# A change to a kernel

A Trainium2 kernel in raw Bass. Each change is traced through the code before it is run; then its result is given, and at the end why.

## The inputs

From the reference program:

~~~python
D_MODEL = 1024
BATCH = 1
SEQ = 512
DEPTH = 2
N_AB_LAYERS = (DEPTH + 1) // 2
N_C_LAYERS = DEPTH // 2
M_HEADS = 4
M_QK_DIM = 64
M_V_DIM = 128
M_CHUNK = 64
GATE_SOFTCAP = 15.0
G_HEADS = 4
G_K_DIM = 128
G_V_DIM = 128
G_CHUNK = 64
SHORT_CONV = 4
C_HEADS = 8
C_K_DIM = D_MODEL // C_HEADS
C_V_DIM = D_MODEL // C_HEADS
C_CHUNK = 32
D_FF = 2816
FFN_CONV = 3
EPS = 1e-6
M_QK = M_HEADS * M_QK_DIM
M_V = M_HEADS * M_V_DIM
G_QK = G_HEADS * G_K_DIM
G_V = G_HEADS * G_V_DIM
AB_SPLITS = (M_QK, M_QK, M_V, M_V, M_HEADS, M_HEADS, G_QK, G_QK, G_V, G_V, G_HEADS, G_HEADS)
AB_SPLIT_IDX = tuple(int(s) for s in np.cumsum(AB_SPLITS)[:-1])
AB_IN = sum(AB_SPLITS)
AB_MIX = M_V + G_V
C_K_TOTAL = C_HEADS * C_K_DIM
C_MIX = C_HEADS * C_V_DIM
C_IN = 2 * C_K_TOTAL + 2 * C_MIX
DEPTH_2 = 1
CHUNK = 64
HEAD_DIM = 64
POOL_WINDOWS = (2, 4, 8, 16)
POOL_WIDTH = D_MODEL // 4
POOL_GROUP = POOL_WIDTH // len(POOL_WINDOWS)
DSA_WIDTH = 3 * D_MODEL // 8
FOX_WIDTH = 3 * D_MODEL // 8
def setup_inputs(seed=0):
    out = dict(first_inputs(seed))
    for name, value in second_inputs(seed + 1).items():
        if name != "x":
            out[name + "_2"] = value
    return out
def setup_inputs(seed=0):
    import zlib
    import numpy as np
    out = dict(_drawn_inputs(seed))
    spreads = {}
    factors = {'norm_g_2': 8.0, 'pool_scale_2': 4.994, 'fox_bf_2': 3.394, 'final_g_2': 2.8}
    for name, (base, spread) in spreads.items():
        noise = np.random.default_rng([zlib.crc32(name.encode()), seed]).standard_normal(out[name].shape)
        drawn = base * np.exp(spread * noise) if base else spread * noise
        out[name] = __import__('jax').numpy.asarray(drawn.astype(out[name].dtype))
    for name, factor in factors.items():
        out[name] = (out[name] * factor).astype(out[name].dtype)
    return out
~~~

## The kernel

This version passes the check below. Parts that the changes do not touch are left out, as marked.

~~~python
from contextlib import ExitStack
import numpy as np
import concourse.bass as bass
from concourse import mybir
from concourse.alu_op_type import AluOpType as ALU
F32 = mybir.dt.float32
F32R = mybir.dt.float32r
U32 = mybir.dt.uint32
ACT = mybir.ActivationFunctionType
AX = mybir.AxisListType.X
P = 128
T = 512
NT = T // P
D = 1024
KD = D // P
FF = 2816
KF = FF // P
EPS = 1e-6
# ... lines 19 to 25 stand in the diff
    CST[_n] = (_at, _w)
    _at += _w
NCST = _at
# ... lines 29 to 42 left out
    def link(self, ins):
        self.n += 1
        ins.then_inc(self.sem, 1)
        self.eng.wait_ge(self.sem, self.base + self.n)
# ... lines 47 to 49 left out
        before, per_step = self.enter
# ... lines 51 to 57 left out
class Core:
    def __init__(self, nc, a):
# ... lines 60 to 68 left out
        self.sq = sb("sq", [P, 2, T], F32)
        self.rstd = sb("rstd", [P, T], F32)
        self.cst = sb("cst_sb", [P, NCST], F32)
        self.col = sb("col_sb", [P, NCOL], F32)
# ... lines 73 to 82 left out
        self.ps = [nc.alloc_psum_tensor(f"bank{i}", [P, T], F32) for i in range(8)]
# ... lines 84 to 107 left out
        high, low = self.ws[s]
# ... lines 109 to 119 left out
    def count(self, slots, split=0, uncounted=0):
# ... lines 121 to 130 left out
    def project(self, out, j, ready=None, first=0, last=KD):
        for m in range(first, last):
            if ready:
                ready(m)
            s = slice(m * P, (m + 1) * P)
            ins = self.product(out, [x[:, s] for x in self.ws[j]], [x[:, m, :] for x in (self.uh, self.ul)], m == 0, m == KD - 1)
        return ins
    def turn(self, out, x):
        for c in range(NT):
            s = slice(c * P, (c + 1) * P)
            ins = self.nc.tensor.transpose(out[:, s], x[:, s], self.c("ident"))
        return ins
# ... lines 143 to 152 left out
    def c(self, name, lo=0, hi=None):
        at, w = CST[name]
        return self.cst[:, at + lo:at + (w if hi is None else hi)]
# ... lines 156 to 158 left out
class Opening:
    def __init__(self, k, tag, gain, slots, turns, tile, product, extra=0, later=False, early=None):
        self.early = early
        self.k, self.gain, self.slots, self.turns, self.tile, self.product, self.extra, self.later = k, gain, slots, turns, tile, product, extra, later
# ... lines 163 to 167 left out
    def high(self, act, m, lo=0, hi=T):
        k = self.k
        k.nc.scalar.activation(k.uh[:, m, lo:hi], k.x[:, m, lo:hi], ACT.Copy, scale=self.gain(m)).then_inc(self.u_high, 1)
    def low(self, dve, m):
        k = self.k
        dve.wait_ge(self.u_high, m + 1 + self.extra)
        k.nc.vector.scalar_tensor_tensor(k.ul[:, m, :], k.x[:, m, :], self.gain(m), k.uh[:, m, :].bitcast(F32), ALU.mult, ALU.subtract).then_inc(self.u_low, 1)
    def square(self, act, m, out):
        k = self.k
        k.nc.scalar.activation(out, k.x[:, m, :], ACT.Square).then_inc(self.squared, 1)
    def gather(self, dve, square, first=1, last=KD):
# ... lines 179 to 207 left out
    def project(self, pe, groups, ones=None):
        k = self.k
        for ms, js in groups:
            for m in ms:
                if m <= self.extra:
                    parts = 1 + self.extra if m == 0 else 1
# ... lines 214 to 343 left out
class KTiles:
# ... lines 345 to 348 left out
        self.pairs, self.split = tiles // 2, k.split
# ... lines 350 to 357 left out
        ins = k.product(k.ps[m][:, :], [x[:, m * P:(m + 1) * P] for x in k.ws[2 + s]], [x[:, :] for x in self.sp2[s]], start, stop)
# ... lines 359 to 364 left out
    def multiply(self, pe, free):
        k, last = self.k, self.tiles - 2
# ... lines 367 to 393 left out
        high, low = self.sp2[s]
        one = lambda x: x.rearrange("p (a t) -> p a t", a=1)
        self.k.nc.vector.tensor_tensor(one(low[:, :]), self.src_tiles[:, bass.ds(n, 1), :], one(high[:, :]).bitcast(F32), ALU.subtract).then_inc(self.src_split, 1)
    def high(self, act):
        k = self.k
        with act.Fori(1, self.pairs) as i:
            for s in range(2):
                k.wait_product(act, 2 * i + s - 2)
                k.split_high(act, 2 + s, i)
                self.src(act, 2 * i + s, s)
    def low(self, dve):
        k = self.k
        with dve.Fori(1, self.pairs) as i:
            for s in range(2):
                k.split_low(dve, 2 + s, 2 * i + s)
                self.rest(dve, 2 * i + s, s)
    def count(self, split):
        self.k.count({2: self.pairs, 3: self.pairs}, split=split, uncounted=2)
class Halves:
    def __init__(self, k, tag, weights, order, heads, ahead=(), own=()):
        self.k, self.weights, self.order, self.ahead = k, weights, order, ahead
# ... lines 415 to 423 left out
    def turn(self, n):
        return n + 2 if n == 7 and self.ahead else n
# ... lines 426 to 435 left out
        high, low = k.ws[s]
# ... lines 437 to 440 left out
    def high(self, act, j):
        k = self.k
        k.nc.scalar.activation(self.u[j][0], k.y[:, self.order[j], :], ACT.Copy).then_inc(self.src_high, 1)
    def low(self, dve, j):
        k = self.k
        dve.wait_ge(self.src_high, j + 1)
        k.nc.vector.tensor_tensor(self.u[j][1], k.y[:, self.order[j], :], self.u[j][0].bitcast(F32), ALU.subtract).then_inc(self.src_split, 1)
# ... lines 448 to 452 left out
        ins = k.product(k.ps[m][:, :], [x[:, c:c + P] for x in k.ws[s]], self.u[j], j == 0, j == KD - 1)
# ... lines 454 to 462 left out
def half_out(k, tag, half, gain_post, gain_next, reload=()):
# ... lines 464 to 469 left out
    parts = [slice(0, T // 2), slice(T // 2, T)]
    def square(m):
        return mx[:, m + 2, :] if 2 <= m < 6 else k.sq[:, m % 2, :]
# ... lines 473 to 567 left out
def half_last(k, half, gain):
# ... lines 569 to 574 left out
    square = lambda m: k.y[:, m, :]
    total = lambda m: k.x[:, m, :] if m < kept else k.ps[m][:, :]
    order = [m for pair in zip(range(kept, KD), list(range(kept)) + [None] * KD) for m in pair if m is not None]
# ... lines 578 to 631 left out
def ffn(k, tag, layer, gain_next, ahead):
# ... lines 633 to 653 left out
    parts = [slice(0, T // 2), slice(T // 2, T)]
# ... lines 655 to 659 left out
    def square(m):
        return mx[:, m + 2, :] if 2 <= m < 6 else k.sq[:, m % 2, :]
    with nc.Block() as block:
# ... lines 663 to 716 left out
        def _(act):
            k.go(first)
            def high(i, s):
                k.wait_product(act, 4 * i + s - 4)
                k.split_high(act, s, i)
            def step(i):
                start, after, last = (isinstance(i, int) and i == x for x in (0, 1, n - 1))
# ... lines 724 to 785 left out
        def _(dve):
            k.go(first)
            ch = Chain(dve, chained)
            def step(i):
                start, after, last = (isinstance(i, int) and i == x for x in (0, 1, n - 1))
# ... lines 791 to 869 left out
def hgrn2(k, weights, half):
# ... lines 871 to 873 left out
    H = HC
    scale = P ** -0.5
# ... lines 876 to 882 left out
    S = sb("c_S", [P, NT - 1, P], F32)
# ... lines 884 to 889 left out
     o_done, osb_ready, osq_ready, nrm_done, rs_ready, y_ready, ch_act, ch_dve) = (sem("c_" + s) for s in (
         "f_taken q_taken g_taken raw_ready v_turned v_ready f_clamped sig_ready ft_ready logf_ready q_ready gate_ready g_ready "
         "kdf_ready e_ready kd_ready qd_ready tr_done kdt_ready kv_done s_ready diff_ready lexp_ready x_ready lv_done at_done "
         "o_done osb_ready osq_ready nrm_done rs_ready y_ready ch_act ch_dve").split())
# ... lines 894 to 905 left out
    def rows(b):
        return P - b if b >= 16 else P
# ... lines 908 to 913 left out
    with nc.Block() as block:
# ... lines 915 to 928 left out
        def _(pe):
            early_products = [(j, m) for j in range(KD - 1) for m in range(4)]
            def project(h, lo, hi):
# ... lines 932 to 940 left out
            def mix(lo, hi):
# ... lines 942 to 1020 left out
        def _(act):
            ch = Chain(act, ch_act)
            def high(h, s):
                k.wait_product(act, 4 * h + s - 4)
                k.split_high(act, s, h)
# ... lines 1026 to 1039 left out
            def silu_gate(h):
                act.wait_ge(g_taken, h + 1)
                if h:
                    act.wait_ge(y_ready, h)
                nc.scalar.activation(gate[:, :], graw[:, :], ACT.Silu).then_inc(gate_ready, 1)
# ... lines 1045 to 1168 left out
        def _(dve):
# ... lines 1170 to 1178 left out
            def low(h, s):
                k.split_low(dve, s, 4 * h + s)
            def take(h, s, out, done):
                k.wait_product(dve, 4 * h + s)
                bank = b_o if h == 1 and s == 0 else k.ps[s]
                nc.vector.tensor_tensor(out[:, :], bank[:, :], k.rn[:, :], ALU.mult).then_inc(done, 1)
# ... lines 1185 to 1196 left out
            def keys(h):
# ... lines 1198 to 1208 left out
                ch.link(nc.vector.tensor_tensor_scan(G[:, :], k.c("reset"), logf[:, :], 0.0, ALU.mult, ALU.add))
# ... lines 1210 to 1224 left out
            def diagonal(h):
                take(h, 3, vraw, raw_ready)
                dve.wait_ge(lv_done, 8 * h + 1)
                nc.vector.tensor_tensor(chunks(at), chunks(b_x0), mask("ident", 0), ALU.mult).then_inc(at_done, 1)
            def state(h):
                dve.wait_ge(e_ready, h + 1)
                dve.wait_ge(kv_done, h + 1)
                ch.link(nc.vector.tensor_copy(S[:, 0, :], b_kv[:, 0:P]))
                ch.link(nc.vector.scalar_tensor_tensor(S[:, 1, :], S[:, 0, :], E[:, 2 * P - 1:2 * P], b_kv[:, P:2 * P], ALU.mult, ALU.add))
                nc.vector.scalar_tensor_tensor(S[:, 2, :], S[:, 1, :], E[:, 3 * P - 1:3 * P], b_kv[:, 2 * P:3 * P], ALU.mult, ALU.add).then_inc(s_ready, 1)
            def out(h):
                dve.wait_ge(osb_ready, h + 1)
                dve.wait_ge(gate_ready, h + 1)
                ch.link(nc.vector.tensor_tensor(gate[:, :], gate[:, :], osb[:, :], ALU.mult))
                dve.wait_ge(rs_ready, h + 1)
                nc.vector.scalar_tensor_tensor(k.y[:, h, :], gate[:, :], k.p("cnorm", h), k.rstd[:, :], ALU.mult, ALU.mult).then_inc(y_ready, 1)
# ... lines 1241 to 1299 left out
HA = 4
CAP = 15.0
@phase
def mlstm(k, weights, ahead):
# ... lines 1304 to 1306 left out
    H = HA
# ... lines 1308 to 1310 left out
    A = sb("decay_rate", [HA, 1], F32)
# ... lines 1312 to 1314 left out
    rows = nc.dram_tensor("row_scratch", (3 * HA, T), F32).ap()
# ... lines 1316 to 1326 left out
    b0, b1, b2, b3, b4, b5, b6, b7 = k.ps
# ... lines 1328 to 1334 left out
     d_masked, st_done, wt_ready, num_done, den_taken, squared, tot_ready, on_scaled, o_turned, y_ready, ch_act, ch_dve, ch_pool) = (sem("m_" + s) for s in (
         "qk_taken og_taken v_taken v_turned v_ready v_ones tapped convolved qk_ready og_clamped og_ready m_spread bcm_ready arg_ready d_ready "
         "d_masked st_done wt_ready num_done den_taken squared tot_ready on_scaled o_turned y_ready ch_act ch_dve ch_pool").split())
    def cs(c):
        return slice(c * P, (c + 1) * P)
# ... lines 1340 to 1345 left out
    with nc.Block() as block:
# ... lines 1347 to 1371 left out
        def _(pe):
            def project(h, s, lo=0, hi=KD):
# ... lines 1374 to 1396 left out
                return nc.tensor.matmul(bank[:, :], k.c("sel", h * P, h * P + P)[0:HA, :], row, start=True, stop=True)
# ... lines 1398 to 1416 left out
            def body(h):
                n, f = h + 1, h + 2
                slots = {H: (0, 1), H + 1: (2, 3)}.get(f, (0, 1, 2))
                units = [(min(f, H), s, m) for s in slots for m in range(KD)]
# ... lines 1421 to 1470 left out
        def _(act):
            ch = Chain(act, ch_act)
            def high(h, s):
                k.wait_product(act, 3 * h + s - 3)
                k.split_high(act, s, h)
            def tap(h):
                act.wait_ge(qk_taken, h + 1)
                nc.scalar.activation(acc[:, :], b_qk(h)[:, :], ACT.Copy, scale=k.p("mconv", 4 * h + 3)).then_inc(tapped, 1)
# ... lines 1479 to 1566 left out
        def _(pool):
            def low(h, s):
                k.split_low(pool, s, 3 * h + s)
            def masked(h):
# ... lines 1571 to 1593 left out
        def _(dve):
            ch = Chain(dve, ch_dve)
            def take(h, s, out, done):
                k.wait_product(dve, 3 * h + s)
                return nc.vector.tensor_tensor(out, (b_qk(h) if s == 0 else k.ps[s])[:, :], k.rn[:, :], ALU.mult).then_inc(done, 1)
# ... lines 1599 to 1609 left out
            def convolve(h):
                dve.wait_ge(tapped, h + 1)
                for t in (2, 1, 0):
                    ins = nc.vector.scalar_tensor_tensor(acc[:, 3 - t:T], b_qk(h)[:, 0:T - 3 + t], k.p("mconv", 4 * h + t), acc[:, 3 - t:T], ALU.mult, ALU.add)
                    if t:
                        ch.link(ins)
                ins.then_inc(convolved, 1)
# ... lines 1617 to 1647 left out
            def out(h):
                dve.wait_ge(o_turned, h + 1)
                dve.wait_ge(og_ready, h + 1)
                nc.vector.scalar_tensor_tensor(k.y[:, h, :], ogs[h % 3], k.p("mnorm", h), b4[:, :], ALU.mult, ALU.mult).then_inc(y_ready, 1)
            def body(h):
# ... lines 1653 to 1675 left out
                if h == 1:
                    dve.wait_ge(gb_in, 32)
                    dve.wait_ge(cols_ready, 1)
                    last = k.bcg[:, 0, :, :].rearrange("p h (c l) -> p h c l", l=P)[:, :, :, P - 1]
# ... lines 1680 to 1716 left out
            nc.vector.tensor_tensor_scan(r_G, k.c("reset")[0:HA, :], r_sp, 0.0, ALU.mult, ALU.add).then_inc(g_rows, 1)
# ... lines 1718 to 1722 left out
def delta(k, weights, out_tiles):
    nc = k.nc
    sem, sb = k.sem, k.sb
    H, NL = HA, len(LEVELS)
    scale = P ** -0.5
    q, kk, v, rk, dec, db, EG, nwT, vn, on, vb, Un = (sb("g_" + s, [P, T], F32) for s in "q k v rk dec db EG nwT vn o vb U_wide".split())
# ... lines 1729 to 1731 left out
    B, HP = 32, P // 2
    Ac, B0, Tc, Uc, Yc = (sb("g_" + s, [P, NT * B], F32) for s in ("A", "B0", "T", "U", "Y"))
    BT = sb("g_BT", [P, 4, NT * B], F32)
    Tn, Y6 = (sb("g_" + s, [P, NT, HP], F32) for s in ("T_wide", "Y_wide"))
    S = sb("g_S", [P, NT - 1, P], F32)
    ss = sb("g_ss", [P, NT], F32)
    epsp = sb("g_eps", [P, 1], F32)
    b0, b1, b2, b3, b4, b5, b6, b7 = k.ps
# ... lines 1740 to 1756 stand in the diff
    y_at = lambda h, l: 6 * h + l
    pairs = [(slice(i, i + B), slice(i + B, i + 2 * B)) for i in (0, 2 * B)]
    col = lambda kind, h, c: k.cols[:, kind, h, c:c + 1]
    def cs(c):
        return slice(c * P, (c + 1) * P)
    def chunks(x, lo=0, n=NT):
        return x[:, lo * P:(lo + n) * P].rearrange("p (c l) -> p c l", l=P)
    def mask(name, lo=0, n=NT):
        return k.c(name, lo, lo + P).rearrange("p (a l) -> p a l", a=1).to_broadcast([P, n, P])
    def c32(c):
        return slice(c * B, (c + 1) * B)
    def rows(r):
        return slice(r * B, (r + 1) * B)
    def small(x):
        return x.rearrange("p (c j) -> p c j", j=B)
    def small_mask(name, l=0):
# ... lines 1773 to 1782 stand in the diff
            more = k.first_loads(sp, [weights[s, :, :] for s in range(4)])
            for n, (s, h) in enumerate(order):
# ... lines 1785 to 1798 left out
        def _(pe):
            def project(s, h, lo, hi):
                for m in range(lo, hi):
                    if m == 0:
# ... lines 1803 to 1812 stand in the diff
                        else:
                            pe.wait_ge(at_ready if s else masked, h)
# ... lines 1815 to 1819 left out
            def turn(bank, x):
                for c in range(NT):
                    ins = nc.tensor.transpose(bank[:, cs(c)], x[:, cs(c)], k.c("ident"))
                return ins
# ... lines 1824 to 1827 left out
            def norms(h):
                bk, bq, _ = banks(h)
                pe.wait_ge(sq_ready, h + 1)
                nc.tensor.matmul(bq[:, :], k.c("ones"), k.sq[:, 0, :], start=True, stop=True)
                nc.tensor.matmul(bk[:, :], k.c("ones"), k.sq[:, 1, :], start=True, stop=True).then_inc(nrm_qk, 1)
            def keys(h):
                bk, bq, bt_ = banks(h)
                pe.wait_ge(qk_ready, h + 1)
# ... lines 1836 to 1842 stand in the diff
                if h == H - 1:
                    pe.wait_ge(s_ready, 3 * H)
# ... lines 1845 to 1855 stand in the diff
                        ins = nc.tensor.matmul(bank[rows(r), c32(c)], lhsT[rows(r), c32(c)], rhs[rows(r), c32(c)],
                                               start=True, stop=True, tile_position=(r * B, r * B))
                return ins
            def level(h, l, fill):
                pe.wait_ge(bt_ready, 4 * h + l)
                pe.wait_ge(t_ready, t_at(h, l - 1))
                blockwise(b4, BT[:, l - 1, :], Tc).then_inc(y_done, 1)
                fill(l, 0)
                pe.wait_ge(y_copied, y_at(h, l))
                if l > 1:
                    pe.wait_ge(u_ready, u_at(h, l - 1))
                else:
                    pe.wait_ge(*((s_ready, 3 * h) if h else (kdb_ready, 1)))
                blockwise(b6, Uc, Yc).then_inc(z_done, 1)
            def level_32(h, fill):
                A = Ats[h % 2]
                pe.wait_ge(t_ready, t_at(h, 4))
# ... lines 1873 to 1879 left out
                pe.wait_ge(u_ready, u_at(h, 4))
                for c in range(NT):
                    for e, o in pairs:
                        if e.start == 0:
                            nc.tensor.matmul(b6[o, c32(c)], Uc[o, c32(c)], Yc[o, c32(c)], start=True, stop=True, tile_position=(o.start, o.start))
                        ins = nc.tensor.matmul(b6[e, c32(c)], Yc[o, c32(c)], Uc[o, c32(c)], start=True, stop=True, tile_position=(o.start, e.start))
# ... lines 1886 to 1898 stand in the diff
                ins.then_inc(z_done, 1)
            def recur(h, fill):
                at, qd, kb, kd = ats[h % 2], qds[h % 2], kbs[h % 2], kds[h % 2]
                pe.wait_ge(u_done, h + 1)
                for c in range(1, NT):
                    ins = nc.tensor.matmul(b4[:, cs(c)], kb[:, cs(c)], Un[:, cs(c)], start=True, stop=True)
                ins.then_inc(w_done, 1)
                pe.wait_ge(qd_ready, h + 1)
                pe.wait_ge(vb_ready, h + 1)
                for c in range(NT):
# ... lines 1909 to 1921 left out
                    if c < NT - 1:
                        nc.tensor.matmul(b6[:, cs(c)], kd[:, cs(c)], vn[:, cs(c)], start=True, stop=True).then_inc(kv_done, 1)
                    ins = nc.tensor.matmul(b7[:, cs(c)], at[:, cs(c)], vn[:, cs(c)], start=c == 0, stop=True)
                ins.then_inc(o_done, 1)
            early_products = [(0, 1), (0, 3), (0, 0), (1, 1), (1, 3), (1, 0), (0, 2), (1, 2), (2, 1), (2, 3), (2, 0), (2, 2)]
            early_products += [(j, m) for j in (3, 4, 5, 6) for m in (1, 3, 0, 2)]
            closing = {(1, 2): 0, (3, 2): 1, (5, 2): 2}
# ... lines 1929 to 1935 stand in the diff
                    if (j, m) in closing:
# ... lines 1937 to 1959 stand in the diff
                fill(1, 1)
                level(h, 2, fill)
                if n == H:
                    turn_o(h - 1)
# ... lines 1964 to 1972 stand in the diff
                if n < H:
# ... lines 1974 to 1984 stand in the diff
            norms(0)
            project(1, 1, 3, KD)
            keys(0)
            project(3, 1, 0, 4)
            for h in range(H):
                body(h)
            mix(19, 28)
            turn_o(H - 1)
            out_tiles.tile(pe, 4, (4, 5, 7))
            pe.wait_ge(y_ready, H)
# ... lines 1995 to 1997 left out
        def _(act):
            ch = Chain(act, ch_act)
            def high(s, h):
                if (s, h) in seq:
                    k.wait_product(act, seq[s, h - 1])
                    k.split_high(act, s, h)
            def tap(h, i):
                act.wait_ge(qk_taken, 2 * h + i + 1)
                if h > 1:
                    act.wait_ge(kk_done, h)
                    act.wait_ge(*((k_turned, h) if i else (qd_ready, h)))
                bank, x = qk1[i] if h == 1 else qk[i]
                nc.scalar.activation(x[:, :], bank[:, :], ACT.Copy, scale=k.p("gconv", 12 * h + 4 * i + 3)).then_inc(qk_tapped, 1)
            def tap_v(h):
                act.wait_ge(v_taken, h + 1)
                if h:
                    act.wait_ge(v_turned, h)
                nc.scalar.activation(v[:, :], b2[:, :], ACT.Copy, scale=k.p("gconv", 12 * h + 11)).then_inc(v_tapped, 1)
            def silu_qk(h, i):
                act.wait_ge(qk_conv, 2 * h + i + 1)
                if h == 1:
# ... lines 2019 to 2034 stand in the diff
                bk, bq, _ = banks(h)
                act.wait_ge(nrm_qk, h + 1)
# ... lines 2037 to 2042 left out
            def decays(h):
                act.wait_ge(arg_ready, h + 1)
                nc.scalar.activation(dec[:, :], dec[:, :], ACT.Exp, scale=-1.0).then_inc(dec_ready, 1)
            def decay_query(h):
                if h:
                    act.wait_ge(qd_ready, h)
                nc.scalar.activation(EG[:, :], k.bcg[:, 0, h, :], ACT.Exp, scale=-1.0).then_inc(eg_ready, 1)
# ... lines 2050 to 2056 stand in the diff
                act.wait_ge(k_turned, h + 1)
                for c in range(NT):
                    nc.scalar.activation(kbs[h % 2][:, cs(c)], b[:, cs(c)], ACT.Copy, scale=col(4, h, c))
                    ins = nc.scalar.activation(kds[h % 2][:, cs(c)], b[:, cs(c)], ACT.Copy, scale=col(3, h, c))
                ins.then_inc(kdb_ready, 1)
            def squares(h):
                act.wait_ge(on_ready, h + 1)
                for c in range(NT):
                    ins = nc.scalar.activation(nwT[:, cs(c)], on[:, cs(c)], ACT.Square, accum_out=ss[:, c:c + 1])
# ... lines 2066 to 2083 left out
            def recur(h):
                n, f = h + 1, h + 2
                act.wait_ge(w_done, h + 1)
                nc.scalar.activation(nwT[:, P:T], b4[:, P:T], ACT.Copy, scale=-1.0).then_inc(nw_ready, 1)
                for c in range(NT):
                    act.wait_ge(vn_done, NT * h + c + 1)
                    nc.scalar.activation(vn[:, cs(c)], b5[:, cs(c)], ACT.Copy).then_inc(vn_ready, 1)
# ... lines 2091 to 2131 stand in the diff
            def last_body(h):
                k.wait_product(act, seq[2, h])
                out_tiles.high(act, 0)
                copy_y(h, 1)
                squares(h - 1)
                normalize(h - 1)
# ... lines 2138 to 2144 stand in the diff
                out_tiles.split_high(act, 1)
                values(h)
                copy_y(h, 4)
# ... lines 2148 to 2153 left out
                act.wait_ge(y_ready, h)
# ... lines 2155 to 2184 left out
        def _(pool):
            ch = Chain(pool, ch_pool)
            def low(s, h):
                if (s, h) in seq:
                    k.split_low(pool, s, seq[s, h])
            def decays(h):
                pool.wait_ge(dec_ready, h + 1)
                ch.link(nc.gpsimd.tensor_tensor(chunks(dec), chunks(dec), mask("upper"), ALU.mult))
                nc.gpsimd.tensor_tensor(db[:, :], dec[:, :], k.bcg[:, 1, h, :], ALU.mult).then_inc(db_ready, 1)
            def decayed(h):
                pool.wait_ge(eg_ready, h + 1)
                pool.wait_ge(qk_ready, h + 1)
                nc.gpsimd.tensor_tensor(qds[h % 2][:, :], q[:, :], EG[:, :], ALU.mult).then_inc(qd_ready, 1)
            def masks(h):
                pool.wait_ge(a_ready, h + 1)
                if h:
# ... lines 2201 to 2223 stand in the diff
            decayed(0)
            for h in range(H):
                body(h)
# ... lines 2227 to 2229 left out
        def _(dve):
            ch = Chain(dve, ch_dve)
            def take(h, i):
                k.wait_product(dve, seq[i, h])
                bank = qk1[i][0] if i < 2 and h == 1 else k.ps[i]
                nc.vector.tensor_tensor(bank[:, :], bank[:, :], k.rn[:, :], ALU.mult).then_inc(qk_taken if i < 2 else v_taken, 1)
            def take_gate(h):
                k.wait_product(dve, seq[3, h])
                nc.vector.tensor_tensor(gates[h % 3][:, :], b3[:, :], k.rn[:, :], ALU.mult).then_inc(gate_taken, 1)
            def convolve(h, i):
# ... lines 2240 to 2250 left out
            def unit(h):
                dve.wait_ge(rqk_ready, h + 1)
                nc.vector.tensor_tensor(kk[:, :], kk[:, :], rk[:, :], ALU.mult)
                nc.vector.tensor_tensor(q[:, :], q[:, :], k.rstd[:, :], ALU.mult).then_inc(qk_ready, 1)
            def scores(h):
# ... lines 2256 to 2259 left out
                nc.vector.tensor_tensor(ats[h % 2][:, :], bq[:, :], dec[:, :], ALU.mult).then_inc(at_ready, 1)
            def first_level(h):
                dve.wait_ge(masked, h + 1)
                if h:
                    dve.wait_ge(bt_ready, 4 * h)
                for r in range(P // B):
                    ins = nc.vector.tensor_copy(small(Ac[rows(r), :]), wide(Ats[h % 2])[rows(r), :, rows(r)])
                ins.then_inc(a_ready, 1)
                dve.wait_ge(a_ready, h + 1)
                nc.vector.tensor_tensor(small(B0[:, :]), small(Ac[:, :]), small_mask("small_levels"), ALU.mult).then_inc(b0_ready, 1)
                dve.wait_ge(b0_ready, h + 1)
                nc.vector.tensor_tensor(small(Uc[:, :]), small_mask("small_ident"), small(B0[:, :]), ALU.subtract).then_inc(u_first, 1)
                dve.wait_ge(u_first, h + 1)
                nc.vector.transpose(Tc[:, :], Uc[:, :]).then_inc(t_ready, 1)
            def level(h, l):
                dve.wait_ge(z_done, y_at(h, l))
                if l < 5:
                    dve.wait_ge(t_ready, t_at(h, l - 1))
                    nc.vector.tensor_tensor(Tc[:, :], Tc[:, :], b6[:, 0:NT * B], ALU.subtract).then_inc(t_ready, 1)
                    dve.wait_ge(t_ready, t_at(h, l))
# ... lines 2280 to 2294 stand in the diff
                dve.wait_ge(kv_done, 3 * h + c + 1)
                if c == 0:
                    nc.vector.tensor_copy(S[:, 0, :], b6[:, cs(0)]).then_inc(s_ready, 1)
                else:
                    dve.wait_ge(s_ready, 3 * h + c)
                    nc.vector.scalar_tensor_tensor(S[:, c, :], S[:, c - 1, :], col(5, h, c), b6[:, cs(c)], ALU.mult, ALU.add).then_inc(s_ready, 1)
            def out(h):
                dve.wait_ge(o_turned, h + 1)
                dve.wait_ge(gate_done, h + 1)
# ... lines 2304 to 2334 stand in the diff
            def last_body(h):
                out_tiles.low(dve, 0)
                take(h, 2)
                level(h, 1)
                convolve(h, 2)
# ... lines 2340 to 2379 left out
HI, DI = 8, 32
# ... lines 2381 to 2386 left out
def shared_inputs(k, weights, pool_w, ahead):
    nc = k.nc
    sem, sb = k.sem, k.sb
    rows = sb("s_rows", [HI, 4, T], F32)
# ... lines 2391 to 2399 left out
    gate_taken, pg_taken = sem("s_gate_taken"), sem("s_pg_taken")
# ... lines 2401 to 2407 left out
    def order(p):
# ... lines 2409 to 2429 left out
    with nc.Block() as block:
# ... lines 2431 to 2442 left out
        def _(pe):
            def project(lo, hi):
# ... lines 2445 to 2478 left out
            def high(n):
                if n >= 4:
                    k.wait_product(act, n - 4)
                k.split_high(act, slot(n), n // 4 if n < NW + 4 else 3)
# ... lines 2483 to 2510 left out
        def _(dve):
            ch = Chain(dve, ch_dve)
            def take(n, out, done=bank_free):
                k.wait_product(dve, n)
                nc.vector.tensor_tensor(out, k.ps[order(n)[0]][:, :], k.rn[:, :], ALU.mult).then_inc(done, 1)
# ... lines 2516 to 2581 left out
def attention(k, fox_weights, dsa_weights, half):
# ... lines 2583 to 2596 left out
    (v_turned, v_copied, gate_done, st_done, logits_ready, max_ready, exp_done, inverted, p_ready, turned, pt_ready, pv_done, y_ready, masked) = (
        sem(f"a_{s}") for s in (
            "v_turned v_copied gate_done st_done logits_ready max_ready exp_done inverted p_ready turned pt_ready pv_done y_ready masked").split())
# ... lines 2600 to 2605 left out
    with nc.Block() as block:
# ... lines 2607 to 2623 left out
        def _(pe):
            def project(i, lo, hi):
# ... lines 2626 to 2645 left out
            def turn(i, n):
# ... lines 2647 to 2666 left out
            def mix(lo, hi):
# ... lines 2668 to 2708 left out
        def _(act):
            def high(i, s):
                k.wait_product(act, 4 * i + s - 4)
                k.split_high(act, s, i)
# ... lines 2713 to 2718 left out
            def body(i):
# ... lines 2720 to 2728 left out
                def turn(n):
                    t = items[n][1]
                    act.wait_ge(turned, NI * i + n + 1)
                    if i or n >= 2:
                        act.wait_ge(pv_done, NI * i + n - 1)
                    nc.scalar.activation(PT[:, n % 2, 0:(t + 1) * P], b_t[:, 0:(t + 1) * P], ACT.Copy).then_inc(pt_ready, 1)
# ... lines 2735 to 2785 left out
        def _(dve):
            raws = (qs, ks, (graw, graw), (vraw, vraw))
            def take(i, s):
# ... lines 2789 to 2797 left out
            def out(i):
                dve.wait_ge(pv_done, NI * i + NI)
                if i:
                    dve.wait_ge(gate_done, i)
                nc.vector.tensor_tensor(y_tile(i), gates[i % 2][:, :], b_o[:, :], ALU.mult).then_inc(y_ready, 1)
# ... lines 2803 to 2843 left out
def program(nc, a):
# ... lines 2845 to 2850 left out
    with ExitStack() as s:
        k.bcg = s.enter_context(nc.sbuf_tensor("delta_bc", [P, 2, HA, T], F32))
        k.cols = s.enter_context(nc.sbuf_tensor("gate_cols", [P, 6, HA, NT], F32))
# ... lines 2854 to 2870 left out
        own = [tuple(s.enter_context(nc.sbuf_tensor(f"mix{j}_{n}", [P, T], F32R))[:, :] for n in ("high", "low")) for j in range(5)]
# ... lines 2872 to 2874 left out
def constants():
    i = np.arange(P)
    s, l = i[:, None], i[None, :]
    parts = {
# ... lines 2879 to 2884 left out
        "sel": np.repeat(s == np.arange(6)[None, :], P, 1),
        "reset": np.broadcast_to((np.arange(T) % P != 0).astype(np.float32), (P, T)),
        "rcount": np.concatenate([1.0 / np.minimum(np.arange(T)[None, :] + 1, np.where(i < 64, a, b)[:, None]) for a, b in ((2, 4), (8, 16))], 1),
    }
# ... lines 2889 to 2894 stand in the diff
        v = v.reshape(-1, P)
        return v.T
# ... lines 2897 to 2904 left out
    parts = {
# ... lines 2906 to 2917 left out
def halves(w, order=range(KD)):
# ... lines 2919 to 2930 left out
    for i, lo in enumerate((1536, 1540, 3592, 3596)):
# ... lines 2932 to 2939 left out
def layout_2(d):
# ... lines 2941 to 2950 left out
    pairs = lambda names: tiles(np.concatenate([part[n][:, P * i:P * i + P] for i in range(3) for n in names], 1))
# ... lines 2952 to 2969 left out
~~~

## The check

Each version is built for the chip and then run in the instruction-level simulator with its race detector on. The run must end, and the outputs must be finite and agree with the reference within bounds. A version can fail by a data race, a semaphore race, a deadlock, NaN or inf, wrong values, a read of memory that it has not written, or a refusal by the build. The simulator fills memory that was never written with NaN and refuses most reads of bytes that still belong to an earlier tile.

## Change 1, to the kernel above

~~~diff
--- before.py
+++ after.py
@@ -19,7 +19,7 @@
 BIG = 1e30
 LEVELS = [1 << n for n in range(7)]
 _CST = [("ident", P), ("ones", P), ("upper", P), ("causal", P), ("chunkdiag", P), ("levels", P * len(LEVELS)),
-        ("reset", T), ("rcount", 2 * T), ("sel", 6 * P), ("small_levels", 32 * 5), ("small_ident", 32)]
+        ("reset", T), ("rcount", 2 * T), ("sel", 6 * P), ("small_levels", 32 * 5), ("small_ident", 32), ("diag", P)]
 CST = {}
 _at = 0
 for _n, _w in _CST:
@@ -1740,17 +1740,17 @@
     qk = ((b0, q), (b1, kk))
     qk1 = ((b7, on), (b0, vn))
     (eps_set, qk_taken, v_taken, gate_taken, qk_tapped, v_tapped, qk_conv, v_conv, v_silu, gate_done, sq_ready, nrm_qk, rqk_ready, qk_ready,
-     k_turned, v_turned, kdb_ready, vb_ready, kk_done, arg_ready, dec_ready, eg_ready, masked, at_ready, db_ready, qd_ready, t_ready, bt_ready, u_first, u_ready, a_ready, b0_ready, nat_ready, u_done, zeroed,
+     k_turned, v_turned, kdb_ready, vb_ready, kk_done, arg_ready, dec_ready, eg_ready, masked, at_ready, db_ready, qd_ready, t_ready, bt_ready, u_first, u_ready, a_ready, b0_ready, nat_ready, qk_silu, u_done,
      y_done, y_copied, z_done, w_done, nw_ready, vn_done, vn_ready, kv_done, s_ready, o_done, on_ready, on_scaled, o_turned, y_ready,
      ch_act, ch_dve, ch_pool) = (sem("g_" + s) for s in (
          "eps_set qk_taken v_taken gate_taken qk_tapped v_tapped qk_conv v_conv v_silu gate_done sq_ready nrm_qk rqk_ready qk_ready "
-         "k_turned v_turned kdb_ready vb_ready kk_done arg_ready dec_ready eg_ready masked at_ready db_ready qd_ready t_ready bt_ready u_first u_ready a_ready b0_ready nat_ready u_done zeroed "
+         "k_turned v_turned kdb_ready vb_ready kk_done arg_ready dec_ready eg_ready masked at_ready db_ready qd_ready t_ready bt_ready u_first u_ready a_ready b0_ready nat_ready qk_silu u_done "
          "y_done y_copied z_done w_done nw_ready vn_done vn_ready kv_done s_ready o_done on_ready on_scaled o_turned y_ready "
          "ch_act ch_dve ch_pool").split())
     k.clear_retired()
-    order = [(0, 0), (1, 0), (2, 0), (3, 0), (0, 1), (1, 1)]
-    for h in range(H):
-        order += [(s, g) for s, g in ((3, h + 1), (0, h + 2), (1, h + 2), (2, h + 1)) if g < H]
+    order = [(0, 0), (1, 0), (2, 0), (3, 0), (0, 1), (1, 1), (3, 1), (2, 1), (0, 2)]
+    for f in range(2, H):
+        order += [(s, g) for s, g in ((1, f), (3, f), (2, f), (0, f + 1)) if g < H]
     seq = {tile: n for n, tile in enumerate(order)}
     t_at = lambda h, l: 5 * h + l + 1
     u_at = lambda h, l: 4 * h + l
@@ -1773,10 +1773,14 @@
         return k.c(name, l * B, l * B + B).rearrange("p (a j) -> p a j", a=1).to_broadcast([P, NT, B])
     def wide(x):
         return x[:, :].rearrange("p (c l) -> p c l", l=P)
+    def spread(x, n=P):
+        return x[0:n, :].rearrange("p (c a j) -> p c a j", a=1, j=B).to_broadcast([n, NT, n // B, B])
+    def diagonal(n=P):
+        return k.c("diag")[0:n, 0:n].rearrange("p (c a j) -> p c a j", c=1, j=B).to_broadcast([n, NT, n // B, B])
     def b_out(h):
         return b3 if h < H - 2 else b0 if h < H - 1 else b6
     def banks(h):
-        return (b4, b5, b6) if h == 0 else (b0, b1, b2)
+        return (b4, b5, b6) if h == 0 else (b0, b1, b3)
     with nc.Block() as block:
         @block.sync
         def _(sp):
@@ -1803,10 +1807,12 @@
                         k.wait_split(pe, seq[s, h])
                         if s == 3:
                             pe.wait_ge(gate_taken, h)
+                            if h >= 2:
+                                pe.wait_ge(kdb_ready, h)
                             if h >= 3:
                                 pe.wait_ge(y_ready, h - 2)
                         elif s == 2:
-                            pe.wait_ge(kdb_ready, h + 1)
+                            pe.wait_ge(v_conv, h)
                         elif h == 1:
                             if s:
                                 pe.wait_ge(qk_conv, 1)
@@ -1836,7 +1842,7 @@
                 four(bk, kk, kk)
                 four(bq, kk, q).then_inc(kk_done, 1)
                 if h:
-                    pe.wait_ge(vb_ready, h)
+                    pe.wait_ge(gate_taken, h + 1)
                 turn(bt_, kk).then_inc(k_turned, 1)
             def turn_o(h):
                 pe.wait_ge(on_scaled, h + 1)
@@ -1845,11 +1851,12 @@
                 elif h == H - 2:
                     pe.wait_ge(masked, H)
                 else:
-                    pe.wait_ge(gate_taken, h + 3)
+                    pe.wait_ge(kdb_ready, h + 3)
                 turn(b_out(h), on).then_inc(o_turned, 1)
             def turn_v(h):
                 pe.wait_ge(v_silu, h + 1)
-                turn(b2, v).then_inc(v_turned, 1)
+                pe.wait_ge(at_ready, h + 1)
+                turn(b5, v).then_inc(v_turned, 1)
             def blockwise(bank, lhsT, rhs):
                 for c in range(NT):
                     for r in range(P // B):
@@ -1886,13 +1893,14 @@
                 ins.then_inc(z_done, 1)
             def level_64(h, fill):
                 A = Ats[h % 2]
-                pe.wait_ge(nat_ready, h + 1)
+                pe.wait_ge(nat_ready, 2 * h + 1)
                 for c in range(NT):
                     ins = nc.tensor.matmul(b4[HP:P, c * HP:c * HP + HP], A[0:HP, c * P + HP:c * P + P], Tn[0:HP, c, :],
                                            start=True, stop=True, tile_position=(0, HP))
                 ins.then_inc(y_done, 1)
                 fill(6, 0)
                 pe.wait_ge(y_copied, y_at(h, 6))
+                pe.wait_ge(nat_ready, 2 * h + 2)
                 for c in range(NT):
                     ins = nc.tensor.matmul(b6[0:HP, c * HP:c * HP + HP], Y6[HP:P, c, :], Un[HP:P, c * P + HP:c * P + P],
                                            start=True, stop=True, tile_position=(HP, 0))
@@ -1929,7 +1937,7 @@
             def mix(lo, hi):
                 for j, m in early_products[lo:hi]:
                     if j == 0:
-                        pe.wait_ge(*((y_ready, H - 1), (at_ready, H), (vb_ready, H), (gate_taken, H))[m])
+                        pe.wait_ge(*((y_ready, H - 1), (at_ready, H), (v_conv, H), (kdb_ready, H))[m])
                         if m == 3:
                             pe.wait_ge(y_ready, H - 2)
                     ins = out_tiles.product(pe, j, m)
@@ -1937,23 +1945,35 @@
                         ins.then_inc(k.proj_done, 1)
             def body(h):
                 n, f = h + 1, h + 2
-                gate_slots = [(1, 0), (2, 0), (3, 0), (4, 0)] if n == 1 else [(1, 0), (1, 1), (2, 0), (2, 1), (3, 0), (4, 0), (5, 0), (6, 0)]
-                chunk_units = [(s, g, m) for s, g in ((0, f), (1, f), (2, n)) for m in range(KD)]
+                units = [(s, n, m) for s in (3, 2) for m in range(KD)]
+                slots = {(1, 0): 1, (1, 1): 1, (2, 0): 2, (2, 1): 1, (3, 0): 1, (3, 1): 1, (4, 0): 1, (5, 1): 2, (6, 0): 1, (6, 1): 1}
+                if h == 0:
+                    units, slots[2, 0] = units[4:], 1
+                chunk_units = [(s, f, m) for s in (0, 1) for m in range(KD)]
+                def give(n):
+                    for s, g, m in units[:n]:
+                        project(s, g, m, m + 1)
+                    del units[:n]
                 def fill(l, i):
                     if n == H and (l, i) > (1, 0):
                         lo = 2 * l + i - 3
                         mix(lo, lo + 1)
-                    if n < H and (l, i) in gate_slots:
-                        lo = gate_slots.index((l, i)) + KD - len(gate_slots)
-                        project(3, n, lo, lo + 1)
+                    if n < H:
+                        give(slots.get((l, i), 0))
+                    if n < H and (l, i) == (5, 0):
+                        norms(n)
                 def fill_chunk(c):
-                    if f < H:
-                        for s, g, m in chunk_units[6 * c:6 * c + 6]:
+                    if n == H:
+                        mix(11 + 2 * c, 13 + 2 * c)
+                    elif f == H:
+                        give(1)
+                    elif c == 0:
+                        give(len(units))
+                    else:
+                        for s, g, m in chunk_units[5 * c - 5:5 * c if c < 3 else None]:
                             project(s, g, m, m + 1)
-                    elif n < H:
-                        project(2, n, 2 * c, 2 * c + 2)
-                    else:
-                        mix(11 + 2 * c, 13 + 2 * c)
+                    if n < H and c == 0:
+                        keys(n)
                     if c == 2 and 0 < h < H - 1:
                         turn_o(h - 1)
                 level(h, 1, fill)
@@ -1964,9 +1984,7 @@
                 fill(2, 1)
                 level(h, 3, fill)
                 fill(3, 1)
-                if n < H:
-                    norms(n)
-                else:
+                if n == H:
                     turn_v(h)
                 level(h, 4, fill)
                 fill(4, 1)
@@ -1974,11 +1992,8 @@
                     turn_v(h)
                 level_32(h, fill)
                 fill(5, 1)
-                pe.wait_ge(zeroed, 2)
                 level_64(h, fill)
                 fill(6, 1)
-                if n < H:
-                    keys(n)
                 recur(h, fill_chunk)
             project(0, 1, 0, KD)
             project(1, 1, 0, 3)
@@ -2019,16 +2034,21 @@
                     act.wait_ge(kk_done, 1)
                     act.wait_ge(*((k_turned, 1) if i else (qd_ready, 1)))
                 x = (qk1 if h == 1 else qk)[i][1]
-                ch.link(nc.scalar.activation(qk[i][1][:, :], x[:, :], ACT.Silu))
+                ins = nc.scalar.activation(qk[i][1][:, :], x[:, :], ACT.Silu)
+                if h:
+                    ins.then_inc(qk_silu, 1)
+                else:
+                    ch.link(ins)
             def square_qk(h, i):
                 ins = nc.scalar.activation(k.sq[:, i, :], qk[i][1][:, :], ACT.Square)
                 if i:
                     ins.then_inc(sq_ready, 1)
-            def silu_gv(h):
+            def silu_gate(h):
                 if h > 2:
                     act.wait_ge(y_ready, h - 2)
                 act.wait_ge(gate_taken, h + 1)
                 nc.scalar.activation(gates[h % 3][:, :], gates[h % 3][:, :], ACT.Silu).then_inc(gate_done, 1)
+            def silu_v(h):
                 act.wait_ge(v_conv, h + 1)
                 nc.scalar.activation(v[:, :], v[:, :], ACT.Silu).then_inc(v_silu, 1)
             def roots(h):
@@ -2050,7 +2070,7 @@
             def values(h):
                 act.wait_ge(v_turned, h + 1)
                 for c in range(NT):
-                    ins = nc.scalar.activation(vb[:, cs(c)], b2[:, cs(c)], ACT.Copy, scale=col(2, h, c))
+                    ins = nc.scalar.activation(vb[:, cs(c)], b5[:, cs(c)], ACT.Copy, scale=col(2, h, c))
                 ins.then_inc(vb_ready, 1)
             def keys(h):
                 b = banks(h)[2]
@@ -2091,41 +2111,54 @@
                     if n == H:
                         continue
                     if c == 0:
+                        if f < H:
+                            tap_v(n)
                         keys(n)
                     if c == 1:
-                        if f < H:
-                            high(2, n)
+                        high(3, f)
                         if h:
                             normalize(h - 1)
+                    if c == 2:
                         if f < H:
                             tap(f, 0)
-                    if c == 2:
-                        high(3, f)
-                        if f < H:
-                            tap(f, 1)
-                        else:
+                        high(2, f)
+                        if f == H:
                             out_tiles.split_high(act, 0)
+                    if c == 3:
+                        high(0, f + 1)
             def body(h):
                 n, f = h + 1, h + 2
                 copy_y(h, 1)
-                tap_v(h)
-                silu_qk(n, 0)
+                if h:
+                    tap(n, 1)
+                    silu_gate(h)
+                else:
+                    high(2, 1)
+                    tap_v(0)
+                    silu_qk(1, 0)
                 copy_y(h, 2)
-                silu_qk(n, 1)
-                square_qk(n, 0)
+                if h:
+                    silu_v(h)
+                    silu_qk(n, 0)
+                else:
+                    silu_qk(1, 1)
+                    silu_gate(0)
                 copy_y(h, 3)
-                square_qk(n, 1)
-                silu_gv(h)
+                if h:
+                    silu_qk(n, 1)
+                else:
+                    silu_v(0)
                 nc.scalar.preload_act_table_set(LNEXP)
                 copy_y(h, 4)
                 decays(n)
-                roots(n)
                 copy_y(h, 5)
                 values(h)
-                high(*((0, f) if f < H else (2, n)))
+                if h == 0:
+                    high(0, 2)
+                roots(n)
                 copy_y(h, 6)
+                high(1, f)
                 decay_query(n)
-                high(1, f)
                 if h:
                     squares(h - 1)
                 recur(h)
@@ -2138,7 +2171,8 @@
                 tap_v(h)
                 copy_y(h, 2)
                 out_tiles.high(act, 1)
-                silu_gv(h)
+                silu_gate(h)
+                silu_v(h)
                 copy_y(h, 3)
                 nc.scalar.preload_act_table_set(LNEXP)
                 out_tiles.high(act, 2)
@@ -2201,23 +2235,33 @@
                     pool.wait_ge(y_done, y_at(h - 1, 4))
                 for l in range(1, 5):
                     nc.gpsimd.tensor_tensor(small(BT[:, l - 1, :]), small(Ac[:, :]), small_mask("small_levels", l), ALU.mult).then_inc(bt_ready, 1)
+            def square(h, i):
+                pool.wait_ge(qk_silu, 2 * (h - 1) + i + 1)
+                pool.wait_ge(nrm_qk, h)
+                x = qk[i][1]
+                ins = nc.gpsimd.tensor_tensor(k.sq[:, i, :], x[:, :], x[:, :], ALU.mult)
+                if i:
+                    ins.then_inc(sq_ready, 1)
             def body(h):
                 n, f = h + 1, h + 2
+                if h == 0:
+                    low(2, 1)
                 if n < H:
+                    square(n, 0)
+                    square(n, 1)
                     decays(n)
-                low(*((0, f) if f < H else (2, n)))
+                if h == 0:
+                    low(0, 2)
+                low(1, f)
                 if n < H:
                     decayed(n)
-                low(1, f)
+                low(3, f)
                 if n < H:
                     masks(n)
-                if f < H:
-                    low(2, n)
-                low(3, f)
+                low(2, f)
+                low(0, f + 1)
                 if n == H - 1:
                     out_tiles.split_low(pool, 0)
-            nc.gpsimd.memset(Un[:, :], 0.0).then_inc(zeroed, 1)
-            nc.gpsimd.memset(Tn[:, :, :], 0.0).then_inc(zeroed, 1)
             low(3, 1)
             decays(0)
             masks(0)
@@ -2280,15 +2324,14 @@
                     nc.vector.transpose(Uc[:, :], Tc[:, :]).then_inc(u_ready, 1)
                 if l == 4:
                     dve.wait_ge(u_ready, u_at(h, 4))
-                    dve.wait_ge(zeroed, 2)
-                    for r in range(P // B):
-                        nc.vector.tensor_copy(wide(Un)[rows(r), :, rows(r)], small(Uc[rows(r), :]))
-                    for r in range(HP // B):
-                        nc.vector.tensor_copy(Tn[rows(r), :, rows(r)], small(Tc[rows(r), :]))
+                    nc.vector.tensor_tensor(Tn[0:HP, :, :].rearrange("p c (a j) -> p c a j", j=B), spread(Tc, HP), diagonal(HP), ALU.mult)
+                    nc.vector.tensor_tensor(Un[:, :].rearrange("p (c a j) -> p c a j", a=P // B, j=B), spread(Uc), diagonal(), ALU.mult)
                 if l == 5:
-                    for e, o in pairs:
-                        nc.vector.tensor_scalar(wide(Un)[e, :, o], small(b6[e, 0:NT * B]), -1.0, None, ALU.mult)
                     nc.vector.tensor_scalar(Tn[B:HP, :, 0:B], small(b6[B:HP, 0:NT * B]), -1.0, None, ALU.mult).then_inc(nat_ready, 1)
+                    for e, o in pairs[::-1]:
+                        ins = nc.vector.tensor_scalar(wide(Un)[e, :, o], small(b6[e, 0:NT * B]), -1.0, None, ALU.mult)
+                        if e.start:
+                            ins.then_inc(nat_ready, 1)
                 if l == 6:
                     nc.vector.tensor_scalar(wide(Un)[0:HP, :, HP:P], b6[0:HP, 0:NT * HP].rearrange("p (c j) -> p c j", j=HP), -1.0, None, ALU.mult).then_inc(u_done, 1)
             def state(h, c):
@@ -2304,31 +2347,33 @@
                 nc.vector.scalar_tensor_tensor(k.y[:, HA + h, :], gates[h % 3][:, :], k.p("gnorm", h), b_out(h)[:, :], ALU.mult, ALU.mult).then_inc(y_ready, 1)
             def body(h):
                 n, f = h + 1, h + 2
-                take(h, 2)
+                last = (n, 1) if h else (0, 2)
+                take(*last)
                 level(h, 1)
-                convolve(h, 2)
+                convolve(*last)
                 level(h, 2)
                 decays(n)
                 level(h, 3)
                 level(h, 4)
-                unit(n)
                 level(h, 5)
                 take_gate(n)
                 level(h, 6)
+                unit(n)
+                if f < H:
+                    take(n, 2)
+                state(h, 0)
                 scores(n)
+                if f < H:
+                    convolve(n, 2)
+                state(h, 1)
                 first_level(n)
-                state(h, 0)
                 if f < H:
                     take(f, 0)
-                state(h, 1)
+                state(h, 2)
+                if h:
+                    out(h - 1)
                 if f < H:
                     convolve(f, 0)
-                    take(f, 1)
-                state(h, 2)
-                if h:
-                    out(h - 1)
-                if f < H:
-                    convolve(f, 1)
                 if h:
                     dve.wait_ge(o_turned, h)
                 copy_out(h)
@@ -2889,6 +2934,7 @@
     j = 32 * (s // 32) + np.arange(32)[None, :]
     parts["small_levels"] = np.concatenate([parts["levels"][s, P * n + j] for n in range(5)], 1)
     parts["small_ident"] = s == j
+    parts["diag"] = s // 32 == l // 32
     return np.concatenate([np.asarray(parts[n], np.float32) for n, _ in _CST], 1)
 def columns(d):
     def fold(v):
~~~

### Trace

1. Hunks in order.
 - `_CST` and `constants()` gain `("diag", P)`: 128 fp32 columns, 512 B per partition.
 - Semaphore `zeroed` becomes `qk_silu`; `order` is rebuilt.
 - `spread` and `diagonal` are added; `banks(h>0)` moves the key turn from b2 to b3.
 - PE waits for b2, b3, b5 and `turn_v` (b2 to b5) change.
 - `nat_ready` counts two per head.
 - Fills, `norms` and `keys` are rescheduled.
 - ACT: `silu_gv` is split, taps and highs move.
 - Pool: `square` for heads 1 to 3; the memsets go.
 - DVE: Tn and Un are written by a masked product; body order changes.

2. Names. The tuple reads `nat_ready, qk_silu, u_done` and the string reads `nat_ready qk_silu u_done`: aligned. Both waits on `zeroed` (PE before `level_64`, DVE at level 4) leave with the memsets. `diag` is last in `_CST` and `parts["diag"]` is a [128,128] comparison. The SBUF total cannot be formed; growth is 512 B.

3. Tile order. It is (0,0)0, (1,0)1, (2,0)2, (3,0)3, (0,1)4, (1,1)5, (3,1)6, (2,1)7, (0,2)8, (1,2)9, (3,2)10, (2,2)11, (0,3)12, (1,3)13, (3,3)14, (2,3)15. Pool lows: (3,1); body 0 gives (2,1), (0,2), (1,2), (3,2), (2,2), (0,3); body 1 gives (1,3), (3,3), (2,3). That is 6 to 15 in order, and the ACT highs follow the same sequence.

 PE, head 0: `units[4:]` has 12 entries; the slots give 1+1+1+1+1+1+1+2+1+1 = 11, and chunk 0 gives the last. Chunks 1, 2, 3 take [0:5], [5:10], [10:16] of (0,2),(1,2). Head 1: 12 of 16 in the slots, 4 in chunk 0. Head 2: 12 plus one per chunk. Every m is covered once, in `seq` order.

4. Does b3 lose data? Writers for head 1 are (3,1), then `turn(bt_, kk)` after `gate_taken >= 2`. ACT copies it, raising `kdb_ready` to 2. (3,2) waits for `gate_taken` 2 and `kdb_ready` 2. In body 1, `turn_o(0)` waits for `kdb_ready` 3, posted by `keys(2)` at ACT chunk 0. `out(0)` then posts `y_ready` 1, which (3,3) awaits through `y_ready, h - 2`. Last, `turn_o(1)` waits for 4, and the mix waits for `kdb_ready` H and `y_ready` 2. Each reuse has its wait.

5. b2 and b5. b2 now holds only the v projection; (2,h) waits for `v_conv, h`, which follows the tap and the last convolve read. Mix m=2 waits for `v_conv` 4.

 `turn_v(h)` into b5 waits for `at_ready, h + 1`, so head 0's `bq` score read is finished. PE's own waits on `vn_ready` in `recur` would cover the previous head's vn reads, though some of those lines are left out. ACT `values` reads b5 and posts `vb_ready`, and `recur` waits for `vb_ready, h + 1` before refilling b5. No overlap shows.

6. b0 and b1. `norms(1)` at `fill(5, 0)` waits for `sq_ready` 2, which follows both silus and so both convolves. `keys(1)` waits for `qk_ready`, behind `roots`. (0,2) waits for `masked` 2 and (1,2) for `at_ready` 2. Closed.

7. Pool squares. For head 1, i=0 waits for `qk_silu >= 1`, i=1 for `>= 2`; head 2 for 3 and 4. `nrm_qk, h` frees k.sq from the previous `norms`. Only the second product increments. The Trainium skill's GPSIMD page warns that cores are not synchronised with each other, but each core reaches the second instruction after its share of the first, and completion needs all eight. These are SBUF fp32 operands, legal on Pool. `tap(2,0)` overwrites q after `qd_ready` 2, behind the Pool square; `tap(2,1)` overwrites kk after `kk_done` 2 and `k_turned` 2.

 The dropped `ch.link` left ACT unlinked to its own silu. The scratch `vn` is rewritten only after `vn_done`, which lies behind `norms(1)` and therefore behind both silus. That also closes.

8. Deadlock at head 0's recurrence. DVE: `unit(1)`, `take(1,2)`, `state(0,0)`, `scores(1)`, `convolve(1,2)`, `state(0,1)`, `first_level(1)`, `take(2,0)`, `state(0,2)`.
 - `unit(1)` needs `roots(1)`, which ACT runs after `values(0)`; `norms(1)` was issued inside `level_32`.
 - `take(1,2)` needs product 7, finished in chunk 0. `keys(1)` there needs `qk_ready` 2 and `gate_taken` 2, both earlier on DVE.
 - `scores(1)` frees b0 for chunk 1.
 - `convolve(1,2)` needs `tap_v(1)`, at ACT chunk 0, behind `v_taken` 2 and `v_turned` 1.
 - `take(2,0)` needs product 8, finished by the first three units of chunk 2. The following (1,2) units need split 9, which Pool does before `decayed(1)`.
 - ACT `tap(2,0)` at c=2 follows its vn copy, so PE is not held.

 Head 1 opens with `take(2,1)` and product 9, already done. (3,2) at `fill(1,0)` needs low(3,2), which Pool reaches before `masks(1)`. Head 2's `fill(1,0)` needs `y_ready` 1 from body 1's `out(0)`. No cycle in the printed lines.

9. `qk_taken` counts: (2,0)=5, (2,1)=6, (3,0)=7, (3,1)=8, matching `2 * h + i + 1`. v takes run 0, 1, 2, then 3 in `last_body`.

10. Masked products. For Tn: output [64,4,2,32], `spread(Tc, HP)` with strides 32,0,1, `diagonal(HP)` with 0,32,1. For Un: [128,4,4,32]. Three free dimensions suit the tensor_tensor form, called three 3-D patterns by the Trainium skill's DVE operand page. Both inputs start at partition 0. Tn[p,c,32a+j] = Tc[p,32c+j] when p//32 = a, else 0, the same blocks as the old copies. Un is wholly covered, so the memset is not missed. Tn's upper 64 rows are no longer written; the printed matmul reads only `Tn[0:HP, c, :]`.

11. Level 5 overwrites zeros that level 4 wrote, on the same engine. Is that ordered? `z_done` of level 5 depends on increments preceding the Tn and Un products, so only DVE program order stands between these writes. The skill's Vector page warns about same-engine read-after-write; it reports no write-after-write fault. Another instruction also lies between each pair (Un product between the Tn writes, Tn strip between the Un writes), and the pipe fills in order. A stricter detector could object; no printed line decides that.

12. `nat_ready`: the Tn strip posts 2h+1. `pairs[::-1]` first writes rows 64:96 and posts 2h+2. The rows 0:32 write posts nothing, but level 6's `u_done` follows it on DVE before `recur`. PE reads Tn after the first and `Un[HP:P]` after the second: sufficient.

13. Activation tables: each body's silus precede `preload_act_table_set(LNEXP)`, and `decays` and `roots` follow it. Fine.

14. Weighing. Counts, bank hand-overs and initialisation agree. The riskiest new access is the full write of Un at level 4, followed by the strips at level 5; DVE order and `nat_ready, 2 * h + 2` close it for PE. What remains is the detector's view of that same-engine overwrite, and the left-out lines. The forecast is a pass.

Verdict before the run: it passes the check (chance of passing: 69 in 100).

### Result

The version failed with a data race.

~~~text
RaceCondition: Single-core race (core 0)
WRITE(g_T_wide) without proper synchronization with prior op WRITE(g_T_wide) which is DVE instruction #194, but this WRITE is only synchronized with DVE instructions through #193.
Prior Instruction I-3474 : DVE TensorTensor wait:S[g_u_ready]>=4 out=[dt.float32@g_T_wide_set:[[256, 64], [1, 256]]] in=[dt.float32@g_T_set:[[128, 64], [32, 4], [0, 2], [1, 32]], dt.float32@cst_sb_set+4032:[[4160, 64], [0, 4], [1, 64]]] op=AluOpType.mult 
Current Instruction I-3477 : DVE TensorScalarPtr wait:S[g_z_done]>=5 out=[dt.float32@g_T_wide_set+8192:[[256, 32], [64, 4], [1, 32]]] in=[dt.float32@bank6_set+16384:[[512, 32], [1, 128]], -1] op0=AluOpType.mult reverse0=False op1=AluOpType.bypass reverse1=False apply_transpose=False is_tensor_scalar_addr=False is_scalar_tensor_tensor=False is_tensor_tensor_scan=False negate_second_output=False  update:S[g_nat_ready]++1
~~~

## Trying a fix

Step 11 found this overwrite and let it pass: I-3474, DVE #194, is the level 4 Tn product, and I-3477 is the level 5 Tn strip, synchronized only through #193, since `z_done` 5 counts nothing after the products. Un's level 5 and 6 strips repeat the slip. One completion wait after the Un product covers all.

~~~diff
--- before.py
+++ after.py
@@ -2326,5 +2326,5 @@
                     dve.wait_ge(u_ready, u_at(h, 4))
                     nc.vector.tensor_tensor(Tn[0:HP, :, :].rearrange("p c (a j) -> p c a j", j=B), spread(Tc, HP), diagonal(HP), ALU.mult)
-                    nc.vector.tensor_tensor(Un[:, :].rearrange("p (c a j) -> p c a j", a=P // B, j=B), spread(Uc), diagonal(), ALU.mult)
+                    ch.link(nc.vector.tensor_tensor(Un[:, :].rearrange("p (c a j) -> p c a j", a=P // B, j=B), spread(Uc), diagonal(), ALU.mult))
                 if l == 5:
                     nc.vector.tensor_scalar(Tn[B:HP, :, 0:B], small(b6[B:HP, 0:NT * B]), -1.0, None, ALU.mult).then_inc(nat_ready, 1)
~~~

The link makes DVE wait for the Un product, #195, which follows #194 in the same queue, so both products are complete before any strip. `unit` already signals two DVE writes with one increment. The level 5 and level 6 strips do not overlap one another. The wait is on DVE's own finished work, so it adds no cycle, and `Chain` keeps its own count. The remaining risk is a second race in the rescheduled banks or left-out lines. Chance of passing: 80 in 100.

The patched version failed with a data race.

~~~text
PsumBankConflict: PSUM bank conflict (core 0): PE WRITE(bank6) and the earlier DVE READ(bank6) both use PSUM bank 6, partitions 0-31, and nothing orders them: the earlier instruction is DVE instruction #198 and engine PE is only synchronized with DVE instructions through #197. Two engines may not access one 2048-byte PSUM bank within the same 32-partition quadrant at the same time, reads included and whether or not their bytes overlap (here partitions 0-31 on DVE and 0-63 on PE): the bank is one single-ported RAM per partition and the hardware does not arbitrate. On trn2 the NEFF runs to completion and NRT reports TRAINIUM_NC_ERROR_TYPE_PSUM_COLLISION (NRT_EXEC_COMPLETED_WITH_ERR, code 1004), a colliding read can return corrupted data and a colliding Activation or DVE write is mostly dropped; measured for every pairing of a PE write, an Activation read or write and a DVE read or write in one block, clean across quadrants and across banks. Order the two with a semaphore wait, or put them on different banks. (neuron-cc's scheduler fences such pairs, in a pass concourse does not run; Ti
~~~

### A second try, on top of the first

The first fault is gone: the run passes both Tn writes, and a second fault that it hid now shows. DVE #194 is the Tn product and #195 the Un product, so #196 is the Tn strip, #197 the Un strip for rows 64:96 and #198 the one for rows 0:32. All three strips read b6. Change 1 wrote `pairs[::-1]` and posts the second `nat_ready` under `if e.start:`, hence on #197. In `level_64` PE waits for `nat_ready, 2 * h + 2`, knows DVE through #197, and writes b6[0:HP] while #198 may still read partitions 0-31. Step 12 saw that this write posts nothing, but weighed only Un, not the bank. The increment must come after both b6 reads. Taking `pairs` in its own order makes rows 64:96 last, and the increment stays on that write. Level 6's last b6 read already posts `u_done`.

~~~diff
--- before.py
+++ after.py
@@ -2329,5 +2329,5 @@
                 if l == 5:
                     nc.vector.tensor_scalar(Tn[B:HP, :, 0:B], small(b6[B:HP, 0:NT * B]), -1.0, None, ALU.mult).then_inc(nat_ready, 1)
-                    for e, o in pairs[::-1]:
+                    for e, o in pairs:
                         ins = nc.vector.tensor_scalar(wide(Un)[e, :, o], small(b6[e, 0:NT * B]), -1.0, None, ALU.mult)
                         if e.start:
~~~

The rows 0:32 strip becomes #197 and the rows 64:96 strip #198, which posts `nat_ready`. PE's existing wait then covers every level 5 read of b6 and the Un rows it uses. The count stays two per head, and PE's first wait still needs only the Tn strip. No wait is added and none stands between the strips, so no cycle arises. The rescheduled hand-overs of b0 to b3 and b5 trace closed where printed; a fault in later heads or left-out lines remains possible. Chance of passing: 80 in 100.

The patched version passed the check.

The run confirms both patches together: the link orders the Tn and Un products before their strips, and the restored `pairs` order puts the second `nat_ready` after every level 5 read of b6. The patched version was not run on a chip. It gives up only PE starting its b6 product before the rows 0:32 strip; the early Tn post and the masked products stay. The link's wait could also stand at level 5, before the first strip. The first try's sentence that the slip repeats in Un's level 5 and 6 strips holds for level 5 alone: the level 6 strip waits for `z_done` of level 6, which PE posts after its wait for `nat_ready, 2 * h + 2`, and that count is posted after the Un product.

## Why change 1 failed

The check does not take DVE program order as order between two overlapping writes: a wait, directly or through another engine, for an increment posted by the first or by a later DVE compute instruction, or an explicit drain, must stand between them. Before the change, the level 4 copies filled diagonal blocks and the strips other blocks, and `zeroed` ordered the memsets. The Trainium skill's Vector and ScalarE queues are strict FIFO, by its TensorE page, so one completion wait after the Un product serves both products.

The second fault has another rule, from the skill's PSUM page: two engines may not use one bank in one quadrant at the same time, reads included. Before PE writes a bank it must therefore have waited for some count that follows the last DVE access to the quadrants of that bank that it writes. Before the change the single `nat_ready` stood on the last of the level 5 writes, after every b6 read.

On a chip (not run), the skill's held model has an instruction start only after every earlier Vector instruction has finished when its output starts in another quadrant than the last. Un's output starts at partition 0, the Tn strip's at 32, so the strip is held. By that model only the checker objects to the double write, and the repair adds the order explicitly. The bank clash is a hazard of the chip itself.

The trace in hindsight. Step 11 reached the very pair and dismissed it. It saw that "only DVE program order stands between these writes", then closed on the skill reporting "no write-after-write fault", on an instruction in between and on "the pipe fills in order". None of these is an order that a semaphore shows. It dismissed the Un overlap on the same grounds.

The printed code gave the opposite hint: `first_level` waits on `a_ready`, `b0_ready` and `u_first`, all raised by DVE itself, and `state` waits on its own `s_ready`. Those waits guard reads after writes, but they show that the kernel does not rest on DVE program order alone. The real ground for a held start, different start quadrants, was not looked up.

Step 12 saw that "the rows 0:32 write posts nothing" and called the waits sufficient. That holds for the Un rows PE reads, but the same instruction reads b6, which PE writes next in partitions 0 to 63, long before `u_done`. Step 14 repeated this when it let `nat_ready, 2 * h + 2` close the access for PE, and its statement that the bank hand-overs agree is false for b6, which no step had traced.

Step 14 did name the detector's view of the same-engine overwrite as what remained. With no line ordering either pair, the forecast of a pass did not follow.

To carry over. When disjoint block copies become one masked write over a whole tile, check that each later write that overlaps it waits, directly or through another engine, for an increment posted by the masked write or by a later compute instruction of its engine, even on the same engine, where an explicit drain between the two also serves. When an increment moves earlier, check also which PSUM bank the instructions now behind it still read.
